# A change to a kernel

A Trainium2 kernel in raw Bass. Each change is traced through the code before it is run; then its result is given, and at the end why.

## The inputs

From the reference program:

~~~python
D_MODEL = 1024
BATCH = 1
SEQ = 512
DEPTH = 1
HEAD_DIM = 64
N_HEADS_NSA = 8
N_KV_NSA = 2
GROUP_NSA = N_HEADS_NSA // N_KV_NSA
N_HEADS_DIL = 8
ROPE_THETA = 500000.0
ROPE_DIM = HEAD_DIM // 4
CMP_BLOCK = 32
CMP_STRIDE = 16
CMP_HIDDEN = 256
SLC_BLOCK = 64
SLC_TOPK = 16
WIN_NSA = 512
DIL_CONFIGS = ((128, 1), (512, 4), (2048, 16))
BAND_BLOCK = 128
SLC_CHUNK = 64
N_EXPERTS = 32
TOP_K = 4
D_FF = D_MODEL
SWIGLU_LIMIT = 7.0
SWIGLU_ALPHA = 1.702
RMS_EPS = 1e-6
NEG_INF = -1e30
FORCE_SCORE = 1e9
Q_NSA = N_HEADS_NSA * HEAD_DIM
KV_NSA = N_KV_NSA * HEAD_DIM
Q_DIL = N_HEADS_DIL * HEAD_DIM
MIX_WIDTH = Q_NSA + Q_DIL
IN_WIDTHS = (Q_NSA, KV_NSA, KV_NSA, KV_NSA, KV_NSA, KV_NSA, KV_NSA, 3 * N_HEADS_NSA, Q_DIL, Q_DIL, Q_DIL)
IN_WIDTH = sum(IN_WIDTHS)
IN_SPLITS = tuple(int(s) for s in np.cumsum(IN_WIDTHS)[:-1])
SCALE = HEAD_DIM ** -0.5
kernel_name = "hybrid_nsa_dilated_moe_layer"
_drawn_inputs = setup_inputs
def setup_inputs(seed: int = 0) -> dict:
    key = jax.random.key(seed)
    ks = jax.random.split(key, 26)
    f32 = jnp.float32
    L = DEPTH
    def nrm(k, shape, scale):
        return jax.random.normal(k, shape, f32) * scale
    def gain(k, shape):
        return 1.0 + 0.05 * jax.random.normal(k, shape, f32)
    start = jax.random.randint(ks[2], (BATCH, 1), 0, 2048, jnp.int32)
    return {
        "x": nrm(ks[0], (BATCH, SEQ, D_MODEL), 1.0),
        "c": nrm(ks[1], (BATCH, D_MODEL), 1.0),
        "positions": start + jnp.arange(SEQ, dtype=jnp.int32)[None, :],
        "w_ada": nrm(ks[3], (L, D_MODEL, 6 * D_MODEL), D_MODEL ** -0.5),
        "b_ada": nrm(ks[4], (L, 6 * D_MODEL), 0.02),
        "g_pre_mix": gain(ks[5], (L, D_MODEL)),
        "g_post_mix": gain(ks[6], (L, D_MODEL)),
        "g_pre_ffn": gain(ks[7], (L, D_MODEL)),
        "g_post_ffn": gain(ks[8], (L, D_MODEL)),
        "w_in": nrm(ks[9], (L, D_MODEL, IN_WIDTH), D_MODEL ** -0.5),
        "cmp_pos": nrm(ks[10], (L, CMP_BLOCK, HEAD_DIM), 0.1),
        "w_cmp_k1": nrm(ks[11], (L, CMP_BLOCK * HEAD_DIM, CMP_HIDDEN), (CMP_BLOCK * HEAD_DIM) ** -0.5),
        "w_cmp_k2": nrm(ks[12], (L, CMP_HIDDEN, HEAD_DIM), CMP_HIDDEN ** -0.5),
        "w_cmp_v1": nrm(ks[13], (L, CMP_BLOCK * HEAD_DIM, CMP_HIDDEN), (CMP_BLOCK * HEAD_DIM) ** -0.5),
        "w_cmp_v2": nrm(ks[14], (L, CMP_HIDDEN, HEAD_DIM), CMP_HIDDEN ** -0.5),
        "g_out_nsa": gain(ks[15], (L, Q_NSA)),
        "g_out_dil": gain(ks[16], (L, Q_DIL)),
        "w_o": nrm(ks[17], (L, MIX_WIDTH, D_MODEL), MIX_WIDTH ** -0.5),
        "w_router": nrm(ks[18], (L, D_MODEL, N_EXPERTS), D_MODEL ** -0.5),
        "b_router": nrm(ks[19], (L, N_EXPERTS), 0.01),
        "w_up": nrm(ks[20], (L, N_EXPERTS, D_MODEL, 2 * D_FF), D_MODEL ** -0.5),
        "b_up": nrm(ks[21], (L, N_EXPERTS, 2 * D_FF), 0.02),
        "w_down": nrm(ks[22], (L, N_EXPERTS, D_FF, D_MODEL), D_FF ** -0.5),
        "b_down": nrm(ks[23], (L, N_EXPERTS, D_MODEL), 0.02),
    }
def setup_inputs(seed=0):
    import zlib
    import numpy as np
    out = dict(_drawn_inputs(seed))
    spreads = {}
    factors = {'b_up': 6.024, 'b_down': 8.0}
    for name, (base, spread) in spreads.items():
        noise = np.random.default_rng([zlib.crc32(name.encode()), seed]).standard_normal(out[name].shape)
        drawn = base * np.exp(spread * noise) if base else spread * noise
        out[name] = __import__('jax').numpy.asarray(drawn.astype(out[name].dtype))
    for name, factor in factors.items():
        out[name] = (out[name] * factor).astype(out[name].dtype)
    return out
~~~

## The kernel

This version passes the check below. Parts that the changes do not touch are left out, as marked.

~~~python
from contextlib import ExitStack
import numpy as np
import concourse.bass as bass
from concourse import mybir
ALU = mybir.AluOpType
ACT = mybir.ActivationFunctionType
AX = mybir.AxisListType
F32 = mybir.dt.float32
BF16 = mybir.dt.bfloat16
I32 = mybir.dt.int32
U32 = mybir.dt.uint32
P = 128
SEQ = 512
D = 1024
NT = SEQ // P
KT = D // P
HD = 64
N_EXP = 32
TOP_K = 4
# ... lines 20 to 22 left out
SLOTS = 32
TILE = 4096
LIMIT = 7.0
ALPHA = 1.702
N_SLC, N_WIN, N_DIL = 0, 1, 2
MAGIC = 12582912.0
MAX_CH = 98
C_ID, C_QUART, C_KEEP = 0, 128, 130
# ... lines 31 to 38 left out
def shape_constants():
# ... lines 40 to 46 left out
        mult = (dist >= 0) * ((dist <= 128).astype(int) + (dist % 4 == 0) + (dist % 16 == 0))
# ... lines 48 to 53 left out
        t[:, C_CM + 32 * i:C_CM + 32 * (i + 1)] = np.where(ok, 0.0, NEG)
    t[:, C_US:C_US + P] = p[:, None] < q[None]
    t[:, C_THIRD] = p // 3
    t[:, C_INVF:C_INVF + 8] = (np.float32(500000.0) ** (-np.arange(8, dtype=np.float32) / np.float32(8)))[None]
    t[::32, C_SEL4] = 1.0
    t[:, C_PCOL] = p
    t[:, C_TOK] = 4 * p
    first = np.where(np.arange(N_EXP) < 2, 65536.0 * (2 - np.arange(N_EXP)), 0.0)
    t[:, C_KEYR:C_KEYR + N_EXP] = (first - np.arange(N_EXP))[None]
    t[0:N_EXP, C_KEYC] = first - np.arange(N_EXP)
    t[:, C_I96:C_I96 + MAX_CH + 1] = np.arange(MAX_CH + 1)[None]
    t[0:N_EXP, C_ORD] = np.array(order_of_ranks())
    quarter = p // SLOTS
    t[:, C_QUART] = quarter
    return t
def hybrid_layer(nc, a, out):
    x_d, c_d, pos_d = a["x"][0], a["c"], a["positions"]
    w_ada = a["w_ada"][0].rearrange("(p j) n -> p j n", j=KT)
    w_in = a["w_in"][0].rearrange("(kt p) n -> p kt n", p=P)
    w_o = a["w_o"][0].rearrange("(kt p) n -> p kt n", p=P)
    w_c1 = [a[n][0].rearrange("(m p) n -> p m n", p=P) for n in ("w_cmp_k1", "w_cmp_v1")]
    w_up = a["w_up"][0].rearrange("e (p z j) n -> z p e (j n)", p=P, z=4)
    w_dn = a["w_down"][0].rearrange("e (y p g) n -> y p e (g n)", p=P, y=2)
    consts = nc.inline_tensor(shape_constants(), name="shape_table").ap()
    xn2_d = nc.dram_tensor("xn2_rows", (4 * SEQ, D // 4), F32).ap()
# ... lines 79 to 85 stand in the diff
        ps = ctx.enter_context(nc.psum_tensor("ps", [P, 8, 512], F32))
        def sem(name):
            return ctx.enter_context(nc.semaphore(name))
        def take(at, *shape, parts=P, dt=F32):
            n = int(np.prod(shape))
            v = arena[0:parts, at:at + (n if dt in (F32, I32, U32) else n // 2)]
            if dt != F32:
                v = v.bitcast(dt)
            if len(shape) > 1:
                names = "abcd"[:len(shape)]
                v = v.rearrange(f"p ({' '.join(names)}) -> p {' '.join(names)}",
                                **{k: s for k, s in zip(names[1:], shape[1:])})
            return v
        def bc(ap, axis, n):
            v = ap.unsqueeze(axis)
            shape = list(v.shape)
            shape[axis] = n
            return v.broadcast_to(shape)
        tiles = [[take((6 * par + n) * TILE, *((2, 2 * D) if n < 4 else (4, D))) for n in range(6)]
                 for par in range(2)]
        PRE_AT, KEEP_AT = 10 * TILE, 12 * TILE
        stage = [take(0, NT, 512), take(2048, NT, 512)]
        xn = take(0, NT, D)
        kdup = take(4096, NT, 6, 2, HD)
# ... lines 110 to 112 left out
        yrows = take(26624, NT, D)
# ... lines 114 to 116 left out
        xs = take(36864, NT, D)
# ... lines 118 to 121 left out
        ygain = [take(24576, 2, D), take(30720, 2, D)]
# ... lines 123 to 125 left out
        w2k, w2v = take(7168, 2, 2, HD), take(7424, 2, HD)
        wv_half = [take(28672, 8, 256), take(4096, 8, 256)]
        bias_f = take(4096, 3 * D // 4)
        bias_b = take(26624, 3, 3 * D // 4, dt=BF16)
        gbf = take(6144, D)
        cur = [KEEP_AT]
        def put(*shape, parts=P, dt=F32):
            n = int(np.prod(shape))
            v = take(cur[0], *shape, parts=parts, dt=dt)
            cur[0] += n if dt in (F32, I32, U32) else (n + 1) // 2
            return v
        ck = put(C_KEEP)
        ident = ck[:, C_ID:C_ID + P]
        bsel = put(3, 4, SLOTS, dt=BF16)
        ab2 = put(16)
        ctab = put(97, parts=1, dt=I32)
        fin = put(20)
        biasw = put(4, D // 4, dt=BF16)
        gidx_all, slot_i, gk = put(MAX_CH, dt=I32), put(16, dt=I32), put(NT, TOP_K)
        idxg = put(1, dt=I32)
        MOE_AT = cur[0]
        xg_in, turned = put(256), put(KT, SLOTS)
        xgT = put(KT, SLOTS)
        sw_g, sw_s, act = put(2, P), put(2, P), put(2, P)
# ... lines 150 to 156 stand in the diff
        kcT, vc4 = put(2, 2, 32), put(2, HD)
        sc8, cvec, ctmp = put(3, 4, 8), put(KT), put(3, KT)
        zero = put(512)
        assert cur[0] <= W_ALL - 1, cur[0]
        cur[0] = PRE_AT
        cf = put(C_ALL - C_KEEP)
        def const(at, n):
            return cf[:, at - C_KEEP:at - C_KEEP + n]
        identb, trib, usb, onesb = [put(P, dt=BF16) for _ in range(4)]
        ordb, expb = put(32, dt=BF16), put(2, dt=BF16)
        mb_b = put(512, dt=BF16)
        cm_b = put(P, dt=BF16)
        v_slc, v_win = put(NT, P), put(NT, P)
        R_AT = cur[0]
        pbuf = put(4, 512)
        ptb = put(3, 512)
        negm, lsum, scl = put(96), put(96), put(4, 2)
        sg = put(NT, 24)
        vt, modc, posT, vp = put(88), put(48), put(16), put(3, KT)
        ab1 = put(16)
        posi, posf = put(NT, dt=I32), put(NT)
        ang, trig, rk = put(NT, 8), put(2, NT, 8), put(2, NT, 8)
        brow = put(32)
        st, orstd = put(6, 8), put(8)
        wr, ones_f = put(KT, 32), put(P)
# ... lines 182 to 184 left out
        vr = pbuf[0:88, 0, 0:P]
        cposr = pbuf[0:16, 1, 0:P]
        mrow = pbuf[:, 2:4, :]
        rope_t = ptb[:, 0:2, :].rearrange("p a (b c) -> p (a b) c", c=256)
        silu_c = ptb[:, 2, 0:KT * 32].rearrange("p (j n) -> p j n", n=32)
        diag = pbuf[:, 0, :].rearrange("p (a b) -> p a b", b=P)
        lg = take(R_AT, NT, 32)
        top8, idx8 = take(R_AT + 128, NT, 8), take(R_AT + 160, NT, 8, dt=U32)
        eidx = take(R_AT + 192, NT, TOP_K)
        onehot = take(R_AT + 256, 16, 32)
        maskb = take(R_AT + 768, NT, 32, dt=BF16)
        off = take(R_AT + 832, 32)
        key_r, key_c, pos_c, nch_c = [take(R_AT + 864 + n, *w, parts=32) for n, w in
                                      ((0, (32,)), (32, (1,)), (33, (1,)), (34, (1,)))]
        above, at_rank, later, at_pos = [take(R_AT + 900 + 16 * n, 32, parts=32, dt=BF16) for n in range(4)]
        before_pos = take(R_AT + 964, 34, parts=32, dt=BF16)
        nch_b = take(R_AT + 984, P, parts=32, dt=BF16)
        flat_e = take(R_AT + 1056, NT, 32)
        prod = take(R_AT + 1280, 16, 32)
        flatk, chunk_of, slot_of = [take(R_AT + 1792 + 16 * n, 16) for n in range(3)]
        gsum = take(R_AT + 1848, NT)
        in_slot = take(R_AT + 2064, 16, SLOTS, dt=BF16)
        in_chunk, tok_chunk = [take(R_AT + 2320 + 784 * n, 16, MAX_CH, dt=BF16) for n in range(2)]
        picked = take(R_AT + 1856, NT, MAX_CH, parts=32, dt=BF16)
# ... lines 209 to 215 stand in the diff
                (("in", 5), 1), (("wo", 0), 0), (("wo", 1), 1)]
        at_ring = {item: n for n, (item, slot) in enumerate(RING)}
        IN_COLS = [(0, 512), (512, 1024), (1024, 1304), (1304, 1816), (1816, 2328), (2328, 2840)]
        def ring_view(n):
            (kind, m), slot = RING[n]
            v = ring[slot]
            if kind == "c1":
                return v.rearrange("p (m n) -> p m n", n=256)
            w = IN_COLS[m][1] - IN_COLS[m][0] if kind == "in" else 512
            return v[:, 0:KT * w].rearrange("p (k n) -> p k n", n=w)
        def before_in_slot(n):
            return [k for k in range(n) if RING[k][1] == RING[n][1]]
        units = [(ty, pr, i) for pr in range(4) for ty in (N_SLC, N_WIN) for i in range(NT)] + \
                [(N_DIL, pr, i) for pr in range(4, 8) for i in range(NT)]
        UNITS, DIL_U = len(units), 32
        def pair_end(pr):
            return 8 * (pr + 1) if pr < 4 else DIL_U + 4 * (pr - 3)
        pair_last = {pair_end(pr) - 1: pr for pr in range(8)}
        consts_in, x_in, vec_in, c_in, pos_in, w2_in, bias_in, wr_in, wv_in = [
            sem(n) for n in ("consts_in", "x_in", "vec_in", "c_in", "pos_in", "w2_in", "bias_in", "wr_in",
                               "wv_in")]
        ring_in = [sem("ring_in0"), sem("ring_in1"), sem("ring_in2")]
        ada_ps, gb_sb = [sem(n) for n in ("ada_ps", "gb_sb")]
        row_turn = sem("row_turn")
# ... lines 240 to 243 left out
        sumsq, ms_ready, root_ready = [sem(n) for n in ("sumsq", "ms_ready", "root_ready")]
# ... lines 245 to 264 left out
        gbf_out, x2_back, idx_moved, act_turn, picked_sb, spread_ps = [
            sem(n) for n in ("gbf_out", "x2_back", "idx_moved", "act_turn", "picked_sb", "spread_ps")]
# ... lines 267 to 272 left out
        glu_ready, sig_ready, act_ready, y_ready, turn = [
            sem(n) for n in ("glu_ready", "sig_ready", "act_ready", "y_ready", "pool_turn")]
        actT_ready = [sem("actT_ready0"), sem("actT_ready1")]
        written = [sem(f"written{n}") for n in range(4)]
        up_ps = [sem("up_ps0"), sem("up_ps1")]
        fin_in, fin_last = [[sem(f"{n}{i}") for i in range(NT)] for n in ("fin_in", "fin_last")]
        first_term, y_tail, out_done, tail_chain, scaled_y = [
            sem(n) for n in ("first_term", "y_tail", "out_done", "tail_chain", "scaled_y")]
# ... lines 281 to 287 left out
        SQ_X, SQ_ALL = 4, 4 + 3 * NT
# ... lines 289 to 298 left out
        def _(sp):
# ... lines 300 to 314 left out
            def load_rows():
                by_place = a["b_ada"][:, 3 * D:5 * D].rearrange("l (z p j) -> p (l z) j", z=2, p=P)
# ... lines 317 to 319 left out
                sp.dma_start(brow[:, :], a["b_router"].broadcast_to([P, 32])).then_inc(wr_in, 16)
            def slot_used(n):
                kind, m = RING[n][0]
                done, count = {"ada": (ada_ps, m + 1), "in": (pj_ps, NT * (m + 1)), "c1": (hid_u, 1),
                               "wo": (wo_ps, 2 * (2 * NT - 1 + m))}[kind]
                sp.wait_ge(done, count)
            for n, ((kind, m), slot) in enumerate(RING):
                if before_in_slot(n):
                    slot_used(before_in_slot(n)[-1])
                if kind == "ada":
                    src = w_ada[:, :, m * 512:(m + 1) * 512]
                elif kind == "in":
                    src = w_in[:, :, IN_COLS[m][0]:IN_COLS[m][1]]
                elif kind == "c1":
                    src = w_c1[0]
                else:
                    src = w_o[:, :, m * 512:(m + 1) * 512]
                sp.dma_start(ring_view(n), src).then_inc(ring_in[slot], 16)
                if (kind, m) == ("ada", 1):
                    load_x()
                if (kind, m) == ("in", 1):
                    load_rows()
                    for dup in range(2):
                        sp.dma_start(w2k[:, :, dup, :], a["w_cmp_k2"][0].rearrange("(j p) d -> p j d", p=P))\
                          .then_inc(w2_in, 16)
                    sp.dma_start(w2v[:, :, :], a["w_cmp_v2"][0].rearrange("(j p) d -> p j d", p=P)).then_inc(w2_in, 16)
# ... lines 346 to 352 stand in the diff
                    sp.wait_ge(tg_ps, at_group[("dup", 5)] + 1)
                    sp.dma_start(wv_half[1], w_c1[1][:, 8:16, :]).then_inc(wv_in, 16)
            def load_tile(n, par, e):
                part = w_up[n] if n < 4 else w_dn[n - 4]
                src = part[:, bass.ds(e, 1)] if not isinstance(e, int) else part[:, e:e + 1]
                sp.dma_start(take((6 * par + n) * TILE, TILE), src.rearrange("p e n -> p (e n)"))\
                  .then_inc(tile_in[par][n], 16)
            def load_bias(b4, e):
                src = bias_d[bass.ds(e, 1)] if not isinstance(e, int) else bias_d[e:e + 1]
                sp.dma_start(biasw[0:36, b4, :], src.rearrange("e r n -> (e r) n")).then_inc(biasw_in[b4], 16)
            sp.wait_ge(bconst, BCONST)
            fill = y_d.rearrange("s (h n) -> (s h) n", h=2).rearrange("(r p) n -> p r n", p=P)
            for n in range(4):
                part = fill[:, 13 * n:min(13 * n + 13, fill.shape[1])]
                sp.dma_start(part, bc(zero, 1, part.shape[1])).then_inc(written[n], 16)
            sp.wait_ge(osum_ps, 1)
            load_tile(0, 0, 0)
            load_tile(1, 0, 0)
            load_tile(4, 0, 0)
            load_tile(5, 0, 0)
            for i in range(NT):
                sp.wait_ge(x2_ready, i + 1)
                sp.dma_start(x2_d[i * P:(i + 1) * P, :], xs[:, i, :]).then_inc(x2_out, 16)
                sp.wait_ge(xn_ready, NT + i + 1)
# ... lines 377 to 393 left out
            load_bias(0, 0)
            load_bias(1, 1)
            sp.wait_ge(idx_ready, 1)
            sp.wait_ge(ctab_ready, 1)
            load_tile(4, 1, 1)
            load_tile(5, 1, 1)
            def of_place(table, q, lo, hi):
                return sp.value_load(ctab[0:1, bass.ds(q + table, 1)] if not isinstance(q, int)
                                     else ctab[0:1, q + table:q + table + 1], min_val=lo, max_val=hi)
            def load_expert(q, b4):
                par = b4 % 2
                e = of_place(ORD, q, 0, N_EXP - 1)
                used = of_place(FIRST, q - 1, 1, MAX_CH)
                load_bias(b4, e)
                for n in range(6):
                    sp.wait_ge(tile_used[n], used)
                    load_tile(n, par, e)
            load_expert(2, 2)
            load_expert(3, 3)
            with sp.Fori(1, N_EXP // 4) as q4:
                for b4 in range(4):
                    load_expert(q4 * 4 + b4, b4)
            sp.wait_ge(gbf_out, 16)
            last = of_place(FIRST, N_EXP - 1, 1, MAX_CH)
# ... lines 418 to 424 stand in the diff
            sp.wait_ge(out_done, 16 * NT)
        @block.gpsimd
        def _(pool):
            pool.dma_start(bias_f[:, 0:512], a["b_up"][0].rearrange("e (h n) -> (e h) n", h=4)).then_inc(bias_in, 16)
            pool.dma_start(bias_f[:, 512:768], a["b_down"][0].rearrange("e (h n) -> (e h) n", h=4)).then_inc(bias_in, 16)
            pool.memset(onesb, 1.0).then_inc(bconst, 1)
            pool.memset(ones_f, 1.0).then_inc(bconst, 1)
            pool.memset(biasw, 0.0).then_inc(bconst, 1)
            pool.memset(zero, 0.0).then_inc(bconst, 1)
            pool.wait_ge(bias_in, 32)
            for part in range(3):
                split = bias_b[:, part, :]
                pool.tensor_copy(split, bias_f).then_inc(bias_split, 1)
                pool.wait_ge(bias_split, 2 * part + 1)
                if part < 2:
                    pool.tensor_tensor(bias_f, bias_f, split, ALU.subtract).then_inc(bias_split, 1)
                    pool.wait_ge(bias_split, 2 * part + 2)
            for part in range(3):
                up_rows = bass.AP(bias_d.tensor, bias_d.offset + part * 256,
                                  [[36 * 256, N_EXP], [6 * 256, 4], [3 * 256, 2], [1, 256]])
                down_rows = bass.AP(bias_d.tensor, bias_d.offset + (24 + part) * 256,
                                    [[36 * 256, N_EXP], [3 * 256, 4], [1, 256]])
                pool.dma_start(up_rows, bias_b[:, part, 0:512]).then_inc(bias_out, 16)
                pool.dma_start(down_rows, bias_b[:, part, 512:768]).then_inc(bias_out, 16)
            pool.wait_ge(x_in, 16 * NT + 16)
            pool.wait_ge(consts_in, 16)
            pool.tensor_copy(identb, ident).then_inc(bconst, 1)
# ... lines 452 to 454 left out
            pool.tensor_copy(ordb, const(C_ORD, 1).broadcast_to([P, 32])).then_inc(bconst, 1)
            pool.tensor_scalar(bsel.rearrange("p y g s -> p (y g) s"), bc(const(C_I96, 12), 2, SLOTS),
# ... lines 457 to 474 left out
            for i in range(NT):
                pool.tensor_scalar(repl[0:32, i].rearrange("p (g s) -> p g s", g=4), bc(ident[0:32, 0:32], 1, 4),
                                   4.0 * P * i if i else 1.0, None, ALU.mult).then_inc(repl_ready, 1)
            pool.wait_ge(xn2_out, 16 * NT)
            def gather():
                pool.indirect_dma_start(xg_in, None, xn2_d, bass.IndirectOffsetOnAxis(idxg, 0)).then_inc(gathered, 16)
# ... lines 481 to 494 left out
            with pool.Fori(0, total - 1) as c:
                pool.wait_ge(gathered, c * 16 + 32)
                pool.sem_inc(turn, 1)
                pool.tensor_copy(idxg, gidx_all[:, bass.ds(c + 2, 1)]).then_inc(idx_moved, 1)
# ... lines 499 to 502 left out
            def fetch(i, k, done):
                n = TOP_K * i + k
                pool.indirect_dma_start(yg[i][k], None, y_d, bass.IndirectOffsetOnAxis(slot_i[:, n:n + 1], 0))\
                    .then_inc(done, 16)
            for n in range(4):
                pool.wait_ge(written[n], early[n])
# ... lines 509 to 512 left out
            for n in range(4):
                pool.wait_ge(written[n], every)
                pool.sem_inc(turn, 1)
            for i in range(NT):
                fetch(i, TOP_K - 1, fin_last[i])
        @block.scalar
        def _(act_e):
# ... lines 520 to 525 left out
            def square(src, col, before):
                act_e.activation(junk, src, ACT.Square, accum_out=st[:, 0, col:col + 1]).then_inc(sumsq, 1)
                act_e.wait_ge(sumsq, before + 1)
# ... lines 529 to 532 left out
            for i in range(NT):
                act_e.activation(xn[:, i, :], xs[:, i, :], ACT.Square, accum_out=st[:, 0, i:i + 1])\
                    .then_inc(sumsq, 1)
# ... lines 536 to 545 left out
            def proj_evac(n):
                for i in range(NT):
# ... lines 548 to 552 left out
                    if n == 0 or n == 3 or n == 4:
# ... lines 554 to 557 left out
                        act_e.activation(stage[1 if n == 4 else 0][:, i, :], b, ACT.Copy).then_inc(pj_ev, 1)
                    elif n == 1:
                        if i == 0:
                            act_e.wait_ge(bias_split, 5)
                        for dup in range(2):
                            act_e.activation(kdup[:, i, :, dup, :], b[:, 0:384].rearrange("p (g d) -> p g d", d=HD),
                                             ACT.Copy)
                        act_e.activation(v_slc[:, i, :], b[:, 384:512], ACT.Copy).then_inc(pj_ev, 1)
                    elif n == 2:
                        for dup in range(2):
                            act_e.activation(
                                stage[1][:, i, 0:256].rearrange("p (g u d) -> p g u d", g=2, u=2)[:, :, dup, :],
                                b[:, 0:128].rearrange("p (g d) -> p g d", d=HD), ACT.Copy)
                        act_e.activation(v_win[:, i, :], b[:, 128:256], ACT.Copy)
                        act_e.activation(sg[:, i, :], b[:, 256:280], ACT.Exp, scale=-1.0).then_inc(pj_ev, 1)
                    else:
                        act_e.activation(v_dil[:, i, :], b, ACT.Copy).then_inc(pj_ev, 1)
            def gelu(i):
                if i == 2:
                    act_e.wait_ge(hid_u, 1)
                    act_e.activation(gel_u, ps[:, 3, 0:256], ACT.Copy).then_inc(gel_in, 1)
# ... lines 579 to 585 left out
            def exps(u):
# ... lines 587 to 591 left out
                for h in range(2):
                    n = 2 * u + h
                    ins = act_e.activation(probs[:, u % 4, h, 0:w], ps[:, u % 2 * 2 + h, 0:w], ACT.Exp,
                                           bias=negm[:, n:n + 1],
                                           accum_out=lsum[:, n:n + 1] if ty != N_DIL else None)
                ins.then_inc(exp_done, 1)
            def scale_first(u):
                act_e.wait_ge(scl_ready, u + 1)
                pb = probs[:, u % 4, 0, 0:P * (units[u][2] + 1)]
                act_e.activation(pb, pb, ACT.Copy, scale=scl[:, u % 4, 0:1]).then_inc(scaled_act, 1)
            def pair_squares(pr):
                act_e.wait_ge(o_ev, pr + 1)
                if pr == 4:
                    act_e.wait_ge(gbf_out, 16)
                act_e.activation(osq[:, pr, :], ps[:, 6 + pr % 2, :], ACT.Square).then_inc(o_sq, 1)
# ... lines 607 to 611 left out
            for u, (ty, pr, i) in enumerate(units):
                if ty == N_DIL:
# ... lines 614 to 616 left out
                    act_e.activation(pT[:, u % 2, :, 0:w], ps[:, 4:6, 0:w], ACT.Copy).then_inc(pt_act, 1)
# ... lines 618 to 628 left out
            for i in range(NT):
                for n in range(2):
                    t = 2 * i + n
                    half = yrows[:, i, 512 * n:512 * (n + 1)]
                    act_e.wait_ge(wo_ps, 2 * t + 1)
                    act_e.activation(half, ps[:, t % 2 * 2, :], ACT.Copy, scale=orstd[:, i:i + 1]).then_inc(y_nsa, 1)
                    act_e.wait_ge(y_sum, t + 1)
                    square(half, 4 * n + i, SQ_X + 3 * i + n)
                root_of(y_norm(i)[0], i)
                act_e.wait_ge(x2_ready, i + 1)
                act_e.activation(xn2[:, i, :], xs[:, i, :], ACT.Square, accum_out=st[:, 5, i:i + 1]).then_inc(sumsq, 1)
                act_e.wait_ge(tile_tr, TILE_2 + 2 * i + 2)
                act_e.activation(hT[:, 4:8, i * P:(i + 1) * P], ps[:, 5, :].rearrange("p (k q) -> p k q", q=P), ACT.Copy)\
                    .then_inc(ev_act, 1)
                root_of(h_norm(i)[0], 4 + i)
            act_e.wait_ge(gx_in, 1)
            act_e.activation(gk, gk, ACT.Exp).then_inc(gx_out, 1)
            act_e.activation(actT[:, 0, 0, 0:16], ab2, ACT.Sigmoid).then_inc(y_ready, 1)
            act_e.wait_ge(ctab_ready, 1)
            total = act_e.value_load(ctab[0:1, FIRST + N_EXP:FIRST + N_EXP + 1], min_val=1, max_val=MAX_CH - 3)
            with act_e.Fori(0, (total + 3) // 4) as four:
                for n in range(4):
                    c = four * 4 + n
                    for y in range(2):
                        act_e.wait_ge(glu_ready, c * 2 + y + 1)
                        act_e.activation(sw_s[:, y], sw_g[:, y], ACT.Sigmoid, scale=ALPHA).then_inc(sig_ready, 1)
# ... lines 655 to 672 stand in the diff
        def _(v):
            links = [0]
            def link(ins):
                links[0] += 1
                ins.then_inc(chain, 1)
                v.wait_ge(chain, links[0])
            def rstd(norm, n, width):
                ss, ms, rt_, r, t = [st[:, row, 0:n] for row in range(5)]
                v.wait_ge(sumsq, SQ_X)
                v.tensor_scalar(ms, ss, 1.0 / width, EPS, ALU.mult, ALU.add).then_inc(ms_ready, 1)
                v.wait_ge(root_ready, norm + 1)
                link(v.reciprocal(r, rt_))
                link(v.tensor_tensor(t, r, r, ALU.mult))
                link(v.tensor_tensor(t, t, ms, ALU.mult))
                link(v.tensor_scalar(t, t, -0.5, 1.5, ALU.mult, ALU.add))
                link(v.tensor_tensor(r, r, t, ALU.mult))
            def rstd_of(place, sums, col):
                k, squares = place
                ms, rt_, r, t = [st[:, row, col:col + 1] for row in range(1, 5)]
                v.wait_ge(sumsq, squares)
                if len(sums) == 2:
                    link(v.tensor_tensor(sums[0], sums[0], sums[1], ALU.add))
                v.tensor_scalar(ms, sums[0], 1.0 / D, EPS, ALU.mult, ALU.add).then_inc(ms_ready, 1)
                v.wait_ge(root_ready, k)
                link(v.reciprocal(r, rt_))
# ... lines 698 to 723 left out
            rstd(NORM_X, 4, D)
# ... lines 725 to 789 left out
            def gain_rows(m, half, n):
                if n:
                    v.wait_ge(diag_ps, n)
                for q in range(4):
                    kt = 4 * half + q
                    col = (16, 40)[m] + kt
                    ins = v.tensor_scalar(diag[:, q, :], ident, modc[:, col:col + 1], None, ALU.mult)
                ins.then_inc(diag_ready, 1)
                v.wait_ge(diag_ps, n + 1)
                v.tensor_copy((gbm, gbf)[m][:, half * 512:(half + 1) * 512], ps[:, 2, :]).then_inc(gb_sb, 1)
# ... lines 800 to 814 left out
            for q in range(4):
                src = bass.AP(kc.tensor, kc.offset + q * SEQ, [[kc.ap[0][0], P], [2, 16], [16, 31]])
# ... lines 817 to 858 left out
            for u in range(2):
                rows = slice(64 * u, 64 * u + 64)
                v.tensor_copy(kcT[rows, :, u, :], ps[rows, 3, 0:64].rearrange("p (g c) -> p g c", g=2))
# ... lines 862 to 953 left out
            def route(i):
# ... lines 955 to 959 left out
                ins = v.tensor_tensor(gk[:, i, :], top8[:, i, 0:TOP_K], top8[:, i, 0:1].broadcast_to([P, TOP_K]),
# ... lines 961 to 964 left out
                mine = onehot[:, TOP_K * i:TOP_K * (i + 1), :]
                link(v.tensor_tensor(mine, bc(const(C_I96, 32), 1, TOP_K), bc(eidx[:, i, :], 2, 32), ALU.is_equal))
                with nc.allow_low_precision("sums of zeros and ones are exact"):
                    v.tensor_reduce(maskb[:, i, :], mine.rearrange("p k e -> p e k"), AX.X, ALU.add)\
# ... lines 969 to 1001 left out
            link(v.tensor_scalar(nch_c, each, 1.0 / SLOTS, (SLOTS - 1.0) / SLOTS - 0.5 + 0.5 / SLOTS,
# ... lines 1003 to 1007 left out
            v.tensor_scalar(nch_b, nch_c.broadcast_to([32, P]), 1.0, None, ALU.max)
# ... lines 1009 to 1015 left out
            link(v.tensor_scalar(off, ps[:, 7, 96:128], float(SLOTS), None, ALU.mult))
# ... lines 1017 to 1019 left out
            link(v.tensor_scalar(chunk_of, flatk, 1.0 / SLOTS, 0.5 / SLOTS - 0.5, ALU.mult, ALU.add))
            link(v.tensor_scalar(chunk_of, chunk_of, MAGIC, MAGIC, ALU.add, ALU.subtract))
            link(v.tensor_tensor(in_chunk, bc(const(C_I96, MAX_CH), 1, 16), bc(chunk_of, 2, MAX_CH), ALU.is_equal))
            link(v.scalar_tensor_tensor(out=slot_of, in0=chunk_of, scalar=-float(SLOTS), in1=flatk, op0=ALU.mult,
                                        op1=ALU.add))
            v.tensor_tensor(in_slot, bc(const(C_I96, SLOTS), 1, 16), bc(slot_of, 2, SLOTS), ALU.is_equal)
# ... lines 1026 to 1028 left out
            link(v.tensor_reduce(gsum, gk, AX.X, ALU.add))
            link(v.reciprocal(gsum, gsum))
            v.tensor_tensor(gk, gk, bc(gsum, 2, TOP_K), ALU.mult)
# ... lines 1032 to 1046 left out
            link(v.tensor_tensor(keep, gk, is_last, ALU.mult))
            link(v.tensor_reduce(far_gate, keep, AX.X, ALU.add))
            for row, top in ((slots4, far), (gk, far_gate)):
# ... lines 1050 to 1054 left out
            def turn_rows(step):
                rows = xg_in.rearrange("p (r j) -> p j r", j=KT)
                v.transpose(turned, rows).then_inc(xg_turned, 1)
            def spread(step):
                step(v.tensor_tensor(turned, turned, bc(ab2[:, 0:8], 2, SLOTS), ALU.mult))
            def shift_rows():
                v.tensor_tensor(xgT, turned, bc(ab2[:, 8:16], 2, SLOTS), ALU.add).then_inc(xgT_ready, 1)
# ... lines 1062 to 1083 left out
                    step(v.scalar_tensor_tensor(out=act[:, y], in0=act[:, y], scalar=1.0, in1=sw_g[:, y], op0=ALU.add,
                                                op1=ALU.mult))
                    v.wait_ge(sig_ready, c * 2 + y + 1)
                    v.tensor_tensor(act[:, y], act[:, y], sw_s[:, y], ALU.mult).then_inc(act_ready, 1)
                    v.wait_ge(act_ready, c * 2 + y + 1)
                    v.transpose(actT[:, y], act[:, y].rearrange("p (r g) -> p g r", g=4)).then_inc(actT_ready[y], 1)
                glu(0)
                v.wait_ge(gathered, c * 16 + 32)
                v.wait_ge(xgT_ready, c + 1)
                turn_rows(step)
                v.wait_ge(xg_turned, c + 2)
                spread(step)
                glu(1)
                v.wait_ge(tile_used[3], c + 1)
                shift_rows()
            assert n_in[0] == PER
            for n in range(6):
                v.memset(act[:, 0, n:n + 1], 0.0).then_inc(glu_ready, 1)
            tail = [0]
            def tstep(ins):
                tail[0] += 1
                ins.then_inc(tail_chain, 1)
                v.wait_ge(tail_chain, tail[0])
            def add_row(i, k):
# ... lines 1108 to 1122 stand in the diff
            v.wait_ge(root_ready, NORM_ALL + 1)
            tstep(v.reciprocal(r, r))
            tstep(v.tensor_tensor(t, r, r, ALU.mult))
            tstep(v.tensor_tensor(t, t, ms, ALU.mult))
# ... lines 1127 to 1133 stand in the diff
        def _(pe):
            pe.wait_ge(consts_in, 16)
            pe.wait_ge(vec_in, 16 * 8)
            pe.transpose(ps[:, 7, 0:88], vr, ident[0:88, 0:88])
            pe.transpose(ps[:, 7, 128:144], cposr, ident[0:16, 0:16]).then_inc(vt_ps, 1)
            pe.wait_ge(silu_ready, 1)
            def arrived(item):
                n = at_ring[item]
                pe.wait_ge(ring_in[RING[n][1]], 16 * (len(before_in_slot(n)) + 1))
                return ring_view(n)
            def ada(n):
                w = arrived(("ada", n))
                if n:
                    pe.wait_ge(row_sb, n)
                for j in range(KT):
                    g = j % 4
                    ins = pe.matmul(ps[32 * g:32 * g + 32, 2, :], silu_c[:, j, :], w[:, j, :],
                                    start=(j < 4), stop=(j >= 4))
                ins.then_inc(ada_ps, 1)
            def ada_t(n):
                pe.wait_ge(row_sb, n + 1)
                if 6 <= n < 10:
                    at, rows = (24, 32)[n // 8], slice(64 * (n % 2), 64 * (n % 2) + 64)
                    for j in range(KT):
                        ins = pe.matmul(ps[rows, 3, at + j:at + j + 1], mrow[:, n % 2, j:512:KT], const(C_SEL4, 1),
# ... lines 1159 to 1164 left out
            def turn_tiles(base, src, ready, count, strided=False, part=range(KT)):
                for kt in part:
                    if kt >= 4:
                        pe.wait_ge((ev_dve, ev_act)[kt % 2], (base + kt - 4) // 2 + 1)
                    for i in range(NT):
                        if kt == 0:
                            pe.wait_ge(ready, count(i))
                        cols = slice(kt, D, KT) if strided else slice(kt * P, (kt + 1) * P)
                        ins = pe.transpose(ps[:, (0 if base else 4) + kt % 4, i * P:(i + 1) * P], src[:, i, cols], ident)
# ... lines 1174 to 1205 left out
            def turn_group(g):
# ... lines 1207 to 1209 left out
                for i in range(NT):
# ... lines 1211 to 1215 left out
                    ins = pe.transpose(ps[:, 4 + g % 4, i * P:(i + 1) * P], src, ident)
# ... lines 1217 to 1237 left out
            def hidden_turned():
                pe.wait_ge(hid_ready, 1)
                pe.wait_ge(gb_sb, 2)
                for j in range(2):
                    ins = pe.transpose(ps[:, 2, j * P:(j + 1) * P], gel_u[:, j * P:(j + 1) * P], ident)
# ... lines 1243 to 1291 left out
            def qk(u):
# ... lines 1293 to 1297 left out
                for h in range(2):
                    rows = slice(HD * h, HD * h + HD)
                    q = (qdil[rows, pr - 4] if ty == N_DIL else qrot[rows, pr])[:, i * P:(i + 1) * P]
                    k = (kdil[rows, pr - 4] if ty == N_DIL else (kslc, kwin)[ty][rows, pr // 2])[:, 0:w]
# ... lines 1302 to 1313 left out
            def turn(u):
# ... lines 1315 to 1318 left out
                for h in range(2):
                    for kb in range(units[u][2] + 1):
                        cols = slice(kb * P, (kb + 1) * P)
                        ins = pe.transpose(ps[:, 4 + h, cols], probs[:, u % 4, h, cols], ident)
                ins.then_inc(tr_done, 1)
            def turn_compressed(g):
# ... lines 1325 to 1327 left out
                for i in range(NT):
                    ins = pe.transpose(ps[:, 7, i * P:(i + 1) * P], p_cmp[:, i, g * P:(g + 1) * P], ident)
# ... lines 1330 to 1382 left out
            for kt in range(KT):
                ins = pe.matmul(ps[:, 4, 0:32], ab2[:, 8 + kt:9 + kt].broadcast_to([P, P]), wr[:, kt, :],
                                start=(kt == 0), stop=(kt == KT - 1))
            ins.then_inc(logit_ps, 1)
            def turn_x2(i):
# ... lines 1388 to 1393 left out
                for half in range(2):
                    for k in range(4):
                        ins = pe.transpose(ps[:, 4 + half, k * P:(k + 1) * P], xs[:, i, 4 * half + k:D:KT], ident)
# ... lines 1397 to 1463 left out
            pe_only = bass.OrderedEngineSet([pe.engine])
            with nc.Fori(0, N_EXP // 4, engines=pe_only, hint_back_edge=True) as q4:
                for b4 in range(4):
                    par = b4 % 2
                    chunks = pe.value_load(ctab[0:1, bass.ds(q4 * 4 + (b4 + NCH), 1)], min_val=1, max_val=16)
                    first = pe.value_load(ctab[0:1, bass.ds(q4 * 4 + (b4 + FIRST), 1)], min_val=0, max_val=MAX_CH)
                    loads = q4 * 32 + 16 * (b4 // 2 + 1)
                    with pe.Fori(0, chunks) as j:
                        c = first + j
                        def out_of(bank, g):
                            return ps[SLOTS * g:SLOTS * (g + 1), bank, 0:256]
                        pe.wait_ge(xgT_ready, c + 1)
                        for y in range(2):
                            for n in range(4):
                                pe.wait_ge(tile_in[par][n], loads)
                                for k in range(2):
                                    for g in range(4):
                                        at = y * D + 256 * g
                                        ins = pe.matmul(out_of(y, g), xgT[:, 2 * n + k, :],
                                                        tiles[par][n][:, k, at:at + 256],
                                                        start=(n == 0 and k == 0), stop=False)
                                if y:
                                    ins.then_inc(tile_used[n], 1)
                            pe.wait_ge(biasw_in[b4], q4 * 16 + 16)
                            for g in range(4):
                                ins = pe.matmul(out_of(y, g), bsel[:, y, g, :], biasw[:, b4, :],
                                                start=False, stop=True)
                            ins.then_inc(up_ps[y], 1)
                        pe.wait_ge(y_ready, c + 1)
                        for g in range(4):
                            pe.matmul(out_of(5, g), bsel[:, 2, g, :], biasw[:, b4, :], start=True, stop=False)
                        for y in range(2):
                            pe.wait_ge(actT_ready[y], c + 1)
                            pe.wait_ge(tile_in[par][4 + y], loads)
                            for k in range(4):
                                for g in range(4):
                                    ins = pe.matmul(out_of(5, g), actT[:, y, k, :],
                                                    tiles[par][4 + y][:, k, 256 * g:256 * (g + 1)],
                                                    start=False, stop=(y == 1 and k == 3))
                            ins.then_inc(tile_used[4 + y], 1)
# ... lines 1504 to 1509 stand in the diff
def kernel(**inputs):
    import concourse.bacc as _bacc
    from concourse.bass_utils import run_bass_kernel_spmd as _run
    nc = _bacc.Bacc("TRN2", target_bir_lowering=False, num_devices=1)
    arrays, args = {}, {}
    for name in _INS:
        arr = np.ascontiguousarray(inputs[name])
        arrays[f"in_{name}"] = arr
        args[name] = nc.dram_tensor(f"in_{name}", arr.shape, mybir.dt.from_np(arr.dtype), kind="ExternalInput").ap()
    out = nc.dram_tensor("out_y", (SEQ, D), F32, kind="ExternalOutput").ap()
    hybrid_layer(nc, args, out)
    r = _run(nc, [arrays], core_ids=[0])
    return np.asarray(r.results[0]["out_y"]).reshape(1, SEQ, D)
~~~

## The check

Each version is built for the chip and then run in the instruction-level simulator with its race detector on. The run must end, and the outputs must be finite and agree with the reference within bounds. A version can fail by a data race, a semaphore race, a deadlock, NaN or inf, wrong values, a read of memory that it has not written, or a refusal by the build. The simulator fills memory that was never written with NaN and refuses most reads of bytes that still belong to an earlier tile.

## Change 1, to the kernel above

~~~diff
--- before.py
+++ after.py
@@ -79,7 +79,7 @@
     x2_d = nc.dram_tensor("x2_rows", (SEQ, D), F32).ap()
     y_d = nc.dram_tensor("slot_rows", (MAX_CH * SLOTS, D), F32).ap()
     bias_d = nc.dram_tensor("bias_parts", (N_EXP, 36, D // 4), BF16).ap()
-    gbf_d = nc.dram_tensor("gain_row", (1, D), F32).ap()
+    gbf_d = nc.dram_tensor("gain_row", (P, D), F32).ap()
     with ExitStack() as ctx:
         W_ALL = 53200
         arena = ctx.enter_context(nc.sbuf_tensor("arena", [P, W_ALL], F32))
@@ -150,7 +150,7 @@
         actT = put(2, 4, SLOTS)
         slot_f = sw_g[:, 0, 0:16]
         repl = act.rearrange("p y n -> p (y n)").bitcast(BF16).rearrange("p (i n) -> p i n", n=P)
-        ybuf = put(4, 256)
+        ybuf = put(D)
         assert cur[0] <= W_ALL, cur[0]
         cur[0] = MOE_AT
         v_dil = put(NT, 512)
@@ -209,7 +209,8 @@
         xn2 = yrows
         yg = [[take((TOP_K * i + k) * D, D) for k in range(TOP_K)] for i in range(NT)]
         x2fin = take(4 * TILE, NT, D)
-        gbf_fin = take(5 * TILE, D)
+        gbf_fin, diag3 = take(5 * TILE, D), take(5 * TILE + D, NT, P)
+        y_ps = [ps[:, 2 * i:2 * i + 2, :] for i in range(NT)]
         RING = [(("ada", 0), 0), (("ada", 1), 1), (("ada", 2), 2), (("ada", 3), 0), (("in", 0), 1), (("ada", 4), 2),
                 (("ada", 5), 0), (("in", 1), 2), (("ada", 6), 0), (("ada", 7), 1), (("in", 2), 0), (("ada", 8), 1),
                 (("ada", 9), 2), (("in", 3), 1), (("ada", 10), 0), (("ada", 11), 2), (("in", 4), 0), (("c1", 0), 2),
@@ -346,7 +347,7 @@
                     sp.dma_start(wr[:, :, :], a["w_router"][0].rearrange("(p k) e -> p k e", p=P)).then_inc(wr_in, 16)
                 if (kind, m) == ("in", 5):
                     sp.wait_ge(gb_sb, 2)
-                    sp.dma_start(gbf_d, gbf[0:1, :]).then_inc(gbf_out, 16)
+                    sp.dma_start(gbf_d, gbf).then_inc(gbf_out, 16)
                 if (kind, m) == ("ada", 11):
                     sp.wait_ge(bias_out, 96)
                     sp.dma_start(wv_half[0], w_c1[1][:, 0:8, :]).then_inc(wv_in, 16)
@@ -418,7 +419,7 @@
             sp.wait_ge(tile_used[4], last)
             sp.wait_ge(tile_used[5], last)
             sp.dma_start(x2fin, x2_d.rearrange("(i p) n -> p i n", p=P)).then_inc(x2_back, 16)
-            sp.dma_start(gbf_fin, gbf_d.broadcast_to([P, D])).then_inc(x2_back, 16)
+            sp.dma_start(gbf_fin, gbf_d).then_inc(x2_back, 16)
             for i in range(NT):
                 sp.wait_ge(fin_dve, i + 1)
                 sp.dma_start(out[i * P:(i + 1) * P, :], yg[i][2]).then_inc(out_done, 16)
@@ -655,18 +656,20 @@
                     act_e.wait_ge(tile_used[5], c + 1)
                     act_e.wait_ge(written[n], four * 16 + 16)
                     act_e.sem_inc(act_turn, 1)
-                    act_e.activation(ybuf[:, n], ps[:, 5, 0:256], ACT.Copy).then_inc(y_ready, 1)
+                    mine = ybuf[SLOTS * n:SLOTS * (n + 1), :]
+                    for g in range(4):
+                        ins = act_e.activation(mine[:, 256 * g:256 * (g + 1)], ps[32 * g:32 * g + 32, 5, 0:256], ACT.Copy)
+                    ins.then_inc(y_ready, 1)
                     act_e.wait_ge(y_ready, c + 2)
                     act_e.sem_inc(act_turn, 1)
-                    rows = y_d[bass.ds(c * SLOTS, SLOTS), :].rearrange("s (g n) -> g s n", g=4)
-                    act_e.dma_start(rows, ybuf[:, n]).then_inc(written[n], 16)
+                    act_e.dma_start(y_d[bass.ds(c * SLOTS, SLOTS), :], mine).then_inc(written[n], 16)
             act_e.activation(fin[:, 16:17], gk[:, 0, 0:1], ACT.Sqrt)
             for i in range(NT):
                 act_e.wait_ge(fin_in[i], 48)
                 act_e.activation(yg[i][0], yg[i][0], ACT.Copy, scale=gk[:, i, 0:1]).then_inc(first_term, 1)
             for i in range(NT):
                 act_e.wait_ge(y_tail, i + 1)
-                act_e.activation(yg[i][3], yg[i][0], ACT.Square, accum_out=fin[:, i:i + 1]).then_inc(sumsq, 1)
+                act_e.activation(yg[i][3].rearrange("p (h n) -> p h n", h=2), y_ps[i], ACT.Square, accum_out=fin[:, i:i + 1]).then_inc(sumsq, 1)
             act_e.wait_ge(ms_ready, NORM_ALL + 1)
             act_e.activation(fin[:, 8:12], fin[:, 4:8], ACT.Sqrt).then_inc(root_ready, 1)
         @block.vector
@@ -1108,15 +1111,17 @@
                 return v.scalar_tensor_tensor(out=yg[i][0], in0=yg[i][k], scalar=gk[:, i, k:k + 1], in1=yg[i][0],
                                               op0=ALU.mult, op1=ALU.add)
             for i in range(NT):
+                v.tensor_scalar(diag3[:, i, :], ident, gk[:, i, 3:4], None, ALU.mult)
+            for i in range(NT):
                 v.wait_ge(first_term, i + 1)
                 tstep(add_row(i, 1))
-                tstep(add_row(i, 2))
+                add_row(i, 2).then_inc(scaled_y, 1)
             v.wait_ge(x2_back, 32)
             for i in range(NT):
-                v.wait_ge(fin_last[i], 16)
-                add_row(i, 3).then_inc(y_tail, 1)
                 v.wait_ge(y_tail, i + 1)
-                v.tensor_tensor(yg[i][1], yg[i][0], gbf_fin, ALU.mult).then_inc(scaled_y, 1)
+                ins = v.tensor_tensor(yg[i][1].rearrange("p (h n) -> p h n", h=2), y_ps[i],
+                                      gbf_fin.rearrange("p (h n) -> p h n", h=2), ALU.mult)
+            tstep(ins)
             ms, r, t = fin[:, 4:8], fin[:, 8:12], fin[:, 12:16]
             v.wait_ge(sumsq, SQ_ALL + NT)
             v.tensor_scalar(ms, fin[:, 0:4], 1.0 / D, EPS, ALU.mult, ALU.add).then_inc(ms_ready, 1)
@@ -1127,7 +1132,6 @@
             tstep(v.tensor_scalar(t, t, -0.5, 1.5, ALU.mult, ALU.add))
             tstep(v.tensor_tensor(r, r, t, ALU.mult))
             for i in range(NT):
-                v.wait_ge(scaled_y, i + 1)
                 v.scalar_tensor_tensor(out=yg[i][2], in0=yg[i][1], scalar=r[:, i:i + 1], in1=x2fin[:, i, :],
                                        op0=ALU.mult, op1=ALU.add).then_inc(fin_dve, 1)
         @block.tensor
@@ -1504,6 +1508,16 @@
             for n in range(3):
                 pe.matmul(ps[0:SLOTS, 7, 0:SLOTS], bsel[:, 0, 0, :], bsel[:, 0, 1, :], start=True, stop=True)\
                     .then_inc(tile_used[5], 1)
+            for i in range(NT):
+                pe.wait_ge(scaled_y, i + 1)
+                for h in range(2):
+                    pe.matmul(y_ps[i][:, h, :], ident, yg[i][0][:, 512 * h:512 * (h + 1)], start=True, stop=False)
+            for i in range(NT):
+                pe.wait_ge(fin_last[i], 16)
+                for h in range(2):
+                    ins = pe.matmul(y_ps[i][:, h, :], diag3[:, i, :], yg[i][3][:, 512 * h:512 * (h + 1)],
+                                    start=False, stop=True)
+                ins.then_inc(y_tail, 1)
 _INS = ["x", "c", "positions", "w_ada", "b_ada", "g_pre_mix", "g_post_mix", "g_pre_ffn", "g_post_ffn", "w_in",
         "cmp_pos", "w_cmp_k1", "w_cmp_k2", "w_cmp_v1", "w_cmp_v2", "g_out_nsa", "g_out_dil", "w_o", "w_router",
         "b_router", "w_up", "b_up", "w_down", "b_down"]
~~~

### Trace

1. Hunks in order.
- `gbf_d` grows from (1, D) to (P, D) in DRAM.
- `ybuf` goes from `put(4, 256)` to `put(D)`, both 1024 words.
- `diag3` is new at 5\*4096+1024 = 21504, 512 words. `y_ps[i]` is banks 2i and 2i+1.
- The SP store and reload of `gbf` now move all 128 partitions.
- ACT evacuates bank 5 in four quadrant copies into `ybuf[32n:32n+32]`, then issues one DMA to `y_d`.
- ACT's final Square reads `y_ps[i]` instead of `yg[i][0]`.
- DVE builds `diag3`. `add_row(i, 2)` increments `scaled_y`, `add_row(i, 3)` is gone, and the gain product reads `y_ps[i]`. The final loop loses its `scaled_y` wait.
- PE gains two identity matmuls and two `diag3` matmuls per row tile, waiting on `scaled_y` and `fin_last` and incrementing `y_tail`.

2. `gbf`. The printed copy fills `gbf[:, half * 512:...]` on all partitions from `ps[:, 2, :]`, so the store has 128 written rows. The `gb_sb` and `gbf_out` waits are unchanged, and `sp.wait_ge(gbf_out, 16)` stands before the reload. The shapes (128, 1024) agree on both sides, and `x2_back` still totals 32.

3. `ybuf` layout. The PE output for group g is on partitions 32g to 32g+31, columns 256g of the result. The copy puts it in `mine[:, 256*g:256*(g+1)]`, row s. The former DMA sent partition (g s) to row s, column block g, so the values in `y_d` are the same. Starts 32n and 32g lie at quadrant starts, and the output is SBUF fp32, read from PSUM by ScalarE, which is permitted.

4. `ybuf` reuse. At four=0, `act_e.wait_ge(written[n], four * 16 + 16)` takes the zero fill's 16. At four=1 it needs 32, that is, the DMA of the same n one round earlier. A last round behaves alike. ScalarE is strict FIFO, the fourth copy increments `y_ready`, and `y_ready >= c+2` (one came from the early Sigmoid) precedes the DMA. PE waits `y_ready >= c+1` before it rewrites bank 5. No gap is left.

5. `diag3` bytes. The range 21504 to 22016 lies within par 0, tile 5 (20480 to 24576), after `gbf_fin`, which ends at 21504. Is place 30's tile 5 still being read when DVE writes? DVE now writes before `first_term`, so that former wait does not protect it. In the DVE loop `v.wait_ge(tile_used[3], c + 1)` covers an up-projection of chunk c. If c reaches the last chunk, that chunk is place 31's, on par 1, and PE matmuls complete in program order, so place 30's reads have ended. The loop bound is left out. The last DMA into this tile is place 30's, waited by PE through `tile_in[0][5]`.

6. `diag3` to PE. Four DVE products precede `add_row(0, 1)`, with DVE strict FIFO, and `tstep` waits for that row's completion. `scaled_y` follows, and PE waits it up to 4 before its `diag3` loop. `ident` is in the kept table, and `gk` was read by the earlier code at the same stage.

7. Tail rows. `add_row(i, 1)` is stepped, then `add_row(i, 2)` increments `scaled_y`: values 1, 2, 3, 4. PE reads `yg[i][0]` after i+1. Nothing writes `yg[i][0]` afterwards. `fin_last[i]` is 16 from the single fetch into `yg[i][3]`. ACT overwrites `yg[i][3]` with Square only after `y_tail`, hence after PE's read.

8. Arithmetic and legality. The first matmul with `start=True` writes gk0 times y0 + gk1 times y1 + gk2 times y2 into each bank, and the second adds gk3 times y3 by the diagonal. Each output is 512 fp32, one bank. Eight open groups occupy eight different banks, so no start clears another group. Off-diagonal zeros meet finite rows. The DVE product has one PSUM input, `gbf_fin` being SBUF.

9. Older users of the banks. ACT's last bank 5 read precedes `first_term`, and DVE's up-projection reads of banks 0 and 1 precede `scaled_y`. Bank 7 was last written by PE itself. Deadlock: PE's extra `tile_used[5]` increments are issued before its new waits, so ACT can leave its loop, fetches follow, then `first_term`, `scaled_y`, `y_tail`. There is no cycle.

10. Removed waits. `scaled_y` in the final loop is replaced by `tstep(ins)` on the last gain product, and DVE is in order, so all `yg[i][1]` are ready. `ms` is covered by `root_ready`.

11. Now the two readers of `y_ps[i]`. ACT: `act_e.wait_ge(y_tail, i + 1)`, then Square on `y_ps[i]`. DVE: `v.wait_ge(y_tail, i + 1)`, then `tensor_tensor(..., y_ps[i], ...)`. For i=0 both wait for the same value 1 and both read banks 0 and 1 on all 128 partitions. Is there any wait of one on the other? ACT's `sumsq` is awaited by DVE only after its whole loop, and ACT waits for DVE only at `ms_ready`, after its own loop. Nothing orders them.

12. In the earlier version both read `yg[i][0]` in SBUF, where the pair was harmless. In PSUM the Trainium skill's PSUM page says any two of TensorE, ScalarE and VectorE on one bank and quadrant at once raise a collision, a ScalarE read with a VectorE read included, and readers get wrong data. Compare `pair_squares`: ACT waits `o_ev`, whose name suggests the other engine's evacuation, before it reads `ps[:, 6 + pr % 2, :]`; the lines that increment it are left out.

13. Middle and last trips: i=2 uses banks 4 and 5, i=3 banks 6 and 7, each with the same shared wait. PE's later writes go to other banks, so PE is not a third party.

14. Weighing. Space, shapes, values and semaphore counts close. The remaining fault is the unordered pair of reads of each `y_ps[i]` by ScalarE and VectorE, released by one `y_tail` value. The doubt is whether the check counts two reads as a conflict; if it does not, the version should pass. The forecast is a PSUM bank conflict at the final Square and gain product.

Verdict before the run: it fails with a data race (chance of passing: 37 in 100).

### Result

The version failed with a data race.

~~~text
PsumBankConflict: PSUM bank conflict (core 0): Activation READ(ps) and the earlier DVE READ(ps) both use PSUM bank 0, partitions 0-31, and nothing orders them: the earlier instruction is DVE instruction #1619 and engine Activation is only synchronized with DVE instructions through #1618.
Prior Instruction I-2852 : DVE TensorTensor wait:S[y_tail]>=1 out=[dt.float32@arena_set+1024:[[53200, 128], [1, 1024]]] in=[dt.float32@ps_set:[[4096, 128], [1, 1024]], dt.float32@arena_set+20480:[[53200, 128], [1, 1024]]] op=AluOpType.mult 
Current Instruction I-1601 : ACT Activation wait:S[y_tail]>=1 out=[dt.float32@arena_set+3072:[[53200, 128], [1, 1024]], dt.float32@arena_set+49587:[[53200, 128], [1, 1]]] in=[dt.float32@ps_set:[[4096, 128], [1, 1024]], 0, 1, 0] func=ActivationFunctionType.Square  update:S[sumsq]++1
~~~

## Trying a fix

Steps 11 and 12 found it: DVE TensorTensor I-2852 and ACT Square I-1601 both wait for `y_tail` >= 1 and read `ps` bank 0, partitions 0-31, unordered. Each product must wait for its tile's Square, which `sumsq` already counts after `SQ_ALL`.

~~~diff
--- before.py
+++ after.py
@@ -1120,4 +1120,5 @@
             for i in range(NT):
                 v.wait_ge(y_tail, i + 1)
+                v.wait_ge(sumsq, SQ_ALL + i + 1)
                 ins = v.tensor_tensor(yg[i][1].rearrange("p (h n) -> p h n", h=2), y_ps[i],
                                       gbf_fin.rearrange("p (h n) -> p h n", h=2), ALU.mult)
~~~

For each i the gain product starts only after ACT's Square of `y_ps[i]` completes, so both banks of every pair have one reader at a time. The printed Squares add up to 4 + 3 * NT before the tail, matching `SQ_ALL`. ACT waits for DVE only at `ms_ready`, after all four Squares, so no cycle arises. The remaining risk is a later fault hidden by this one, such as in the final rows; that looks small. Chance of passing: 90 in 100.

The patched version passed the check.

The run confirms that ordering the pair clears the conflict and that the counts close; the patched version was not run on a chip. The patch cures the fault. It gives up the overlap of a tile's Square with that tile's product, and the kept `y_tail` wait in DVE's loop is now redundant. "Each product must wait for its tile's Square" is too strong: a Square waiting for its tile's product would also order the two reads.

## Why change 1 failed

The deciding rule is that two engines may not use one PSUM bank and quadrant at once, reads included; the run and the Trainium skill's PSUM page agree on it. Before change 1 both engines read `yg[i][0]` in SBUF, so no bank was shared. That page measured overlapping ScalarE and VectorE reads as error 1004 with mostly wrong data, so on a chip the kernel would likely end with that error and wrong values whenever the reads overlap.

The trace in hindsight. The forecast was right, by the real cause. Steps 11 and 12 decided it, and they hold. The result settles step 14's doubt: the checker does count two reads as a conflict. The patched version's pass bears out the rest of the weighing as far as this check goes. Step 5 rests partly on the left-out bound of the DVE loop, step 9 on left-out up-projection reads, and step 12's `pair_squares` comparison on a semaphore's name.

To carry over. When a change moves a buffer from SBUF to PSUM, list every engine that reads or writes it and check that any two accesses by different engines to one bank and quadrant are ordered. Two such reads that are released by the same increment, with nothing else to order them, are a bank conflict.
